# A change to a kernel

A Trainium2 kernel in raw Bass. Each change is traced through the code before it is run; then its result is given, and at the end why.

## The inputs

From the reference program:

~~~python
D_MODEL = 1024
BATCH = 1
SEQ = 512
DEPTH = 1
D_PLE = 256
HEAD_DIM = 64
ROPE_DIM = HEAD_DIM // 4
ROPE_THETA = 500000.0
N_HEADS_A = 8
N_HEADS_B = 8
WIDTH_A = N_HEADS_A * HEAD_DIM
WIDTH_B = N_HEADS_B * HEAD_DIM
N_IDX_HEADS = 8
IDX_DIM = 64
TOPK_MAX = 256
Q_BLOCK = 128
EPS = 1e-6
NEG = -1e30
SPLITS = (WIDTH_A, HEAD_DIM, HEAD_DIM, WIDTH_A,
          N_IDX_HEADS * IDX_DIM, IDX_DIM, N_IDX_HEADS,
          WIDTH_B, WIDTH_B, WIDTH_B, N_HEADS_B, WIDTH_B)
D_IN = sum(SPLITS)
ROPE_THETA_2 = 10000.0
BLOCK = 128
SWA_HEADS = 8
SWA_KV_HEADS = 2
SWA_GROUP = SWA_HEADS // SWA_KV_HEADS
WINDOW = 128
MLA_HEADS = 8
MLA_NOPE_DIM = 64
MLA_ROPE_DIM = 32
MLA_V_DIM = 64
MLA_QK_DIM = MLA_NOPE_DIM + MLA_ROPE_DIM
Q_LORA_RANK = 384
KV_LORA_RANK = 256
D_FF = -(-8 * D_MODEL // (3 * 256)) * 256
IN_WIDTH = int(sum(IN_SIZES))
IN_OFFSETS = [int(v) for v in np.cumsum(IN_SIZES)[:-1]]
_drawn_inputs = setup_inputs
def setup_inputs(seed=0):
    out = dict(first_inputs(seed))
    for name, value in second_inputs(seed + 1).items():
        if name != "x":
            out[name + "_2"] = value
    return out
def setup_inputs(seed=0):
    import zlib
    import numpy as np
    out = dict(_drawn_inputs(seed))
    spreads = {}
    factors = {'g_post': 4.427,
     'g_ple': 4.707,
     'mix_norm_g_2': 8.0,
     'swa_sinks_2': 182.463,
     'q_norm_g_2': 8.0,
     'kv_norm_g_2': 8.0,
     'ffn_norm_g_2': 5.708,
     'final_norm_g_2': 23.931}
    for name, (base, spread) in spreads.items():
        noise = np.random.default_rng([zlib.crc32(name.encode()), seed]).standard_normal(out[name].shape)
        drawn = base * np.exp(spread * noise) if base else spread * noise
        out[name] = __import__('jax').numpy.asarray(drawn.astype(out[name].dtype))
    for name, factor in factors.items():
        out[name] = (out[name] * factor).astype(out[name].dtype)
    return out
~~~

## The kernel

This version passes the check below. Parts that the changes do not touch are left out, as marked.

~~~python
from contextlib import ExitStack
import numpy as np
import concourse.bass as bass
from concourse import mybir
F32 = mybir.dt.float32
F32R = mybir.dt.float32r
BF16 = mybir.dt.bfloat16
ALU = mybir.AluOpType
ACT = mybir.ActivationFunctionType
P = 128
S = 512
NB = S // P
D = 1024
KD = D // P
DH = 64
H = 8
# ... lines 17 to 30 left out
SM_KI, SM_WI, SM_FB, SM_KA, SM_VA = 0, 64, 72, 80, 144
# ... lines 32 to 125 left out
        self.name, self.index = name, index
# ... lines 127 to 137 left out
NU = NB * H
# ... lines 139 to 156 left out
PT_W = NB * (NB + 1)
RING = 5
LAG_R, LAG_T, LAG_HI, LAG_LO, LAG_PV = 2, 4, 4, 5, 8
# ... lines 160 to 213 left out
def build(nc, dram, out):
    ctx = ExitStack()
    with ctx:
        def sb(name, shape, dt=F32):
            return ctx.enter_context(nc.sbuf_tensor(name, shape, dt))
        def sem(name):
            return ctx.enter_context(nc.semaphore(name))
        def place(name, offset, shape, dt=F32):
            with ExitStack() as st:
                if offset:
                    st.enter_context(nc.sbuf_tensor("below_" + name, [P, int(offset * 256)], F32))
                return st.enter_context(nc.sbuf_tensor(name, shape, dt))
        rT = sb("rT", [P, NB])
# ... lines 227 to 253 left out
        qiS = place("qiS", 40, [P, H, S], F32R)
# ... lines 255 to 272 stand in the diff
        qaS = place("qaS", 8, [P, H, S], F32R)
        gA, gB = place("gA", 115, [P, NB, S]), place("gB", 32, [P, NB, S])
        sgM = [place(f"sgM{i}", at, [P, NB, S]) for i, at in enumerate((123, 0, 8, 92))]
# ... lines 276 to 282 left out
        zH, zL = place("zH", 115, [P, NB, S], F32R), [place(f"zL{i}", at, [P, 2, S], F32R) for i, at in enumerate((16, 36))]
        z_hi1 = [t[:, j, :] for t in (zH, uH) for j in range(NB)]
        z_lo1 = [zL[j // 2][:, j % 2, :] for j in range(NB)] + [uL[:, j, :] for j in range(NB)]
        pT2 = place("pT2", 0, [P, 2, PT_W, P], F32R)
        tm2 = place("tm2", 16, [P, NB, S])
        sp2 = place("sp2", 24, [P, NB, H, P], F32R)
        sqS = place("sqS", 40, [P, H, S], F32R)
# ... lines 290 to 296 stand in the diff
        ql = place("ql", 92.5, [P, NB, QR])
        cqH, cqL = place("cqH", 28, [P, 3, S], F32R), place("cqL", 34, [P, 3, S], F32R)
        kvl = place("kvl", 88, [P, NB, KVR + MR])
# ... lines 300 to 306 stand in the diff
        sgN0, sgN1, sgN3 = place("sgN0", 115, [P, NB, S]), place("sgN1", 123, [P, NB, S]), place("sgN3", 28, [P, NB, S])
# ... lines 308 to 310 left out
        uH2, uL2 = place("uH2", 40, [P, KD, S], F32R), place("uL2", 56, [P, KD, S], F32R)
# ... lines 312 to 320 left out
        def tab(name):
            o, w = _C[name]
            return cst[:, o - P:o - P + w]
# ... lines 324 to 326 left out
        filled = [sem(f"filled{i}") for i in range(8)]
        emptied = [sem(f"emptied{i}") for i in range(8)]
        w_landed = [sem(f"w_landed{i}") for i in range(2)]
        w_hi_ready, w_lo_ready, w_used = sem("w_hi_ready"), sem("w_lo_ready"), sem("w_used")
        x_landed = [sem(f"x_landed{i}") for i in range(4)]
        gains_landed, cst_landed, small_landed, p_landed = sem("gains_landed"), sem("cst_landed"), sem("small_landed"), sem("p_landed")
        ones_ready, half_ready = sem("ones_ready"), sem("half_ready")
        sq_ready, sum_ready, rt_ready = sem("sq_ready"), sem("sum_ready"), sem("rt_ready")
        diag_ready = sem("diag_ready")
        a_hi_ready, a_lo_ready = sem("a_hi_ready"), sem("a_lo_ready")
        roped, kr_copied = sem("roped"), sem("kr_copied")
        logf_ready, cum_stored = sem("logf_ready"), sem("cum_stored")
        cum_landed = [sem(f"cum_landed{i}") for i in range(2)]
        lf_in, lf_ln = sem("lf_in"), sem("lf_ln")
        scored, idx_done, chosen = sem("scored"), sem("idx_done"), sem("chosen")
        qb_scaled = sem("qb_scaled")
        biased, exped = sem("biased"), sem("exped")
        u_mul, u_hi_ready, u_lo_ready = sem("u_mul"), sem("u_hi_ready"), sem("u_lo_ready")
        gate_ready = sem("gate_ready")
        split_hi, split_lo, v_lo_ready = sem("split_hi"), sem("split_lo"), sem("v_lo_ready")
        row_inv, scaled, sinked, p_hi = sem("row_inv"), sem("scaled"), sem("sinked"), sem("p_hi")
        pair_hi_ready, pair_lo_ready = sem("pair_hi_ready"), sem("pair_lo_ready")
        head_landed = [sem(f"head_landed{i}") for i in range(2)]
        mla_hi_ready, mla_lo_ready = sem("mla_hi_ready"), sem("mla_lo_ready")
        x_back, x_stored = sem("x_back"), sem("x_stored")
        sg_ready, z_ready = sem("sg_ready"), sem("z_ready")
        p_hi_ready, p_lo_ready = sem("p_hi_ready"), sem("p_lo_ready")
        x_new, y_ready = sem("x_new"), sem("y_ready")
        ql_sq, ql_r, ql_scaled = sem("ql_sq"), sem("ql_r"), sem("ql_scaled")
        c_hi_ready, c_lo_ready = sem("c_hi_ready"), sem("c_lo_ready")
        mk_ready = sem("mk_ready")
# ... lines 358 to 363 stand in the diff
            return ((tQ, tK)[part][:, :], (qbT, kbT)[part][:, 0, :], (tQ, tK)[part][:, :], (qbT, kbT)[part][:, 1, :])[j].bitcast(F32R)
        def pair_lo(part, j):
            return (qbT, kbT)[part][:, j, :].bitcast(F32R)
        def att_done(name):
            b, n = USE[name + ".o"][H - 1]
            return emptied[b], n + 1
# ... lines 370 to 372 left out
        def wait_emptied(eng, stage, i):
            b, n = USE[stage][i]
            eng.wait_ge(emptied[b], n + 1)
        def bank_of(stage, i):
            return bank[USE[stage][i][0]]
        def empties(ins, stage, i):
            ins.then_inc(emptied[USE[stage][i][0]], 1)
# ... lines 380 to 391 left out
        def p_views(a, i, pt, part):
            h, b = a.units[i]
            at = [p_place(a, h, kb, b) for kb in p_order(a, h, b)]
# ... lines 395 to 409 left out
        def _(sp_):
            sp_.dma_start(gv[:], dram["gains"]).then_inc(gains_landed, 16)
            xv = dram["xT"].rearrange("(k p) t -> p k t", p=P)
            def load(c):
# ... lines 414 to 418 left out
                for arr, r0, c0, w, off in ps:
                    src = dram[arr][0, r0:r0 + per * P, c0:c0 + w].rearrange("(k p) n -> p k n", p=P)
                    sp_.dma_start(v[:, :, off:off + w], src).then_inc(w_landed[c % 2], 16)
            def load_cum(h):
                sp_.dma_start(cB[:, h % 2, :], cum_dram[h:h + 1, :].broadcast_to([P, S])).then_inc(cum_landed[h % 2], 16)
            def stack_head(h):
# ... lines 425 to 427 left out
                hi, lo = ([f(p, h // 2)[r, :] for p in range(2)] for f in (pair_hi, pair_lo))
# ... lines 429 to 477 left out
        def _(pool):
# ... lines 479 to 493 left out
            def lo_quarter(c, q):
                n = CHUNKS[c][0] * CHUNKS[c][1] // 4
                at = slice(q * n, q * n + n)
                if q == 0:
                    pool.wait_ge(w_hi_ready, c + 1)
                ins = pool.tensor_tensor(out=w_lo[:, c % 2, at], in0=w_raw[:, c % 2, at],
# ... lines 500 to 519 left out
            def split_pair(j):
                for p, t in enumerate((qbT, kbT)):
                    pool.wait_ge(pair_hi_ready, 2 * j + p + 1)
                    pool.tensor_tensor(out=pair_lo(p, j), in0=t[:, j, :], in1=pair_hi(p, j).bitcast(F32),
                                       op=ALU.subtract).then_inc(pair_lo_ready, 1)
            def split_head(h):
                for p, (t, m_) in enumerate(((mqT, mQ), (mkT, mK))):
                    pool.wait_ge(mla_hi_ready, 2 * h + p + 1)
                    pool.tensor_tensor(out=m_[0:MQK, h % 2, 1, :], in0=t[0:MQK, h, :],
                                       in1=m_[0:MQK, h % 2, 0, :].bitcast(F32), op=ALU.subtract).then_inc(mla_lo_ready, 1)
# ... lines 530 to 545 left out
        def _(act):
            nxt = [0]
            def hi_through(c_end):
                for c in range(nxt[0], min(c_end + 1, len(CHUNKS))):
# ... lines 550 to 553 left out
                    act.activation(w_hi[:, c % 2, 0:n], w_raw[:, c % 2, 0:n], ACT.Copy).then_inc(w_hi_ready, 1)
# ... lines 555 to 558 left out
            def evac(stage, i, dst, src=None, scale=1.0):
                wait_filled(act, stage, i)
                src = bank_of(stage, i)[:] if src is None else src
                empties(act.activation(dst, src, ACT.Copy, scale=scale), stage, i)
            def square(n, j, src):
# ... lines 564 to 566 left out
                act.activation(sq[:, j % 2, :], src, ACT.Square).then_inc(sq_ready, 1)
# ... lines 568 to 571 left out
            def hi_half(c, q):
                n = CHUNKS[c][0] * CHUNKS[c][1] // 2
                at = slice(q * n, q * n + n)
# ... lines 575 to 584 left out
                act.activation(t, t, ACT.Silu).then_inc(gate_ready, 1)
            def gate_sigmoid(block, q):
# ... lines 587 to 601 stand in the diff
                            wait_filled(act, name + ".o", u // NB - 2)
                        wait_filled(act, name + ".t", u)
                        act.activation(p_views(a, u, pt, 0), t_view(a, u), ACT.Copy).then_inc(p_hi, 1)
                    if 0 <= i < NU:
                        h, b = a.units[i]
                        k0, k1 = a.keys(b)
                        s = sc_[:, i % RING, 0:(k1 - k0) * P]
                        act.wait_ge(biased, a.index * NU + i + 1)
                        act.activation(s, s, ACT.Exp, bias=nbias[:, i:i + 1], scale=scale,
                                       accum_out=sums[:, i:i + 1]).then_inc(exped, 1)
                        if name == "swa":
                            act.activation(rsum[:, i:i + 1], snk[:, 0, h:h + 1], ACT.Exp,
                                           bias=nbias[:, i:i + 1]).then_inc(sinked, 1)
                    for n, at in enumerate(SIDE_SPLIT[name]):
                        if at <= i < at + 2:
                            hi_half(UNITS[SIDE[name][1]][0] + n, i - at)
                    if name == "dsa" and i > NU:
                        silu((i - NU - 1) // NB, (i - NU - 1) % NB)
                    if name == "mla" and i > NU:
                        gate_sigmoid(2, i - NU - 1)
                    if SIDE_NEXT <= i < SIDE_NEXT + 2:
                        hi_half(UNITS[SIDE[name][1]][0] + 2, i - SIDE_NEXT)
            def split_high(tm_, st, n_roped):
                act.wait_ge(roped, n_roped)
# ... lines 626 to 631 stand in the diff
            act.wait_ge(gains_landed, 16)
            for j in range(KD):
                act.wait_ge(x_landed[j // 2], 16)
                act.activation(aH[:, j, :], xT[:, j, :], ACT.Copy, scale=gv[:, GV["pre"] + j:GV["pre"] + j + 1]).then_inc(a_hi_ready, 1)
# ... lines 636 to 651 left out
            hi_through(UNITS["sm"][0] + UNITS["sm"][1] + 1)
# ... lines 653 to 655 left out
                evac("qb", j, qbT[:, j, :])
            act.wait_ge(roped, 3)
# ... lines 658 to 664 stand in the diff
                if i >= RING:
                    act.wait_ge(idx_done, i - RING + 1)
                wait_filled(act, "idx", i)
                empties(act.activation(sp[:, i % RING, 0:nk], bank_of("idx", i)[:, 0:nk], ACT.Relu), "idx", i)
            ahead("kb")
            evac("cum", 0, cT[:, :], src=bank_of("cum", 0)[0:H, :], scale=-8.0)
            for j in range(NB):
                evac("kb", j, kbT[:, j, :])
# ... lines 673 to 681 stand in the diff
            split_high(tmA, spA, 4)
            hi_through(UNITS["m0"][0])
# ... lines 684 to 690 stand in the diff
                if i == 3:
                    hi_through(UNITS["m2"][0] + 1)
# ... lines 693 to 702 left out
            def sums_high(base, y, z_hi, next_y, next_w):
                for t in range(KD):
# ... lines 705 to 709 left out
                    act.activation(z_hi[t], y[:, t, :], ACT.Copy).then_inc(u_hi_ready, 1)
            sums_high(0, yA, z_hi1, "yb1", "wo0")
            for j in range(2):
                act.wait_ge(p_landed, 16)
                act.activation(pH[:, j, :], pr[:, j, :], ACT.Copy).then_inc(p_hi_ready, 1)
# ... lines 715 to 727 left out
            for j in range(KD):
                act.wait_ge(x_new, j + 1)
                act.activation(aH[:, j, :], xT[:, j, :], ACT.Copy).then_inc(a_hi_ready, 1)
# ... lines 731 to 750 left out
            for j in range(KD):
                act.wait_ge(x_new, 8 + j + 1)
                act.activation(aH[:, j, :], xT[:, j, :], ACT.Copy, scale=gv[:, GV["mix"] + j:GV["mix"] + j + 1]).then_inc(a_hi_ready, 1)
# ... lines 754 to 758 left out
            for b in range(NB):
                evac("sq", b, tm2[:, b, :], scale=rT[:, b:b + 1])
            ahead("skv")
            for b in range(NB):
                evac("skv", b, skv[:, b, :], src=bank_of("skv", b)[:, 0:256], scale=rT[:, b:b + 1])
            hi_through(UNITS["skv"][0] + UNITS["skv"][1] + 1)
            split_high(tm2, sp2, 4 + NB)
            act.wait_ge(roped, 4 + 2 * NB)
# ... lines 767 to 773 stand in the diff
                for b in range(NB):
                    evac(u, b, t[:, b, :], src=bank_of(u, b)[:, 0:full], scale=rT[:, b:b + 1])
# ... lines 776 to 782 left out
                act.activation(qs[:, n, 4:8], qs[:, n, 0:4], ACT.Sqrt, scale=1.0 / w, bias=EPS).then_inc(ql_r, 1)
            hi_through(UNITS["n0"][0] + 1)
            for stage, tiles, dst, g, base in (("t.cq", 3, cqH, "q", 0), ("t.ck", 2, ckH, "kv", 3)):
                for j in range(tiles):
# ... lines 787 to 793 stand in the diff
                for b in range(NB):
                    evac(f"uq{i}", b, uq[i][:, b, :], src=bank_of(f"uq{i}", b)[:, 0:QR])
            for i in range(2):
                ahead(f"ukv{i}")
                for b in range(NB):
# ... lines 799 to 811 stand in the diff
                act.activation(uH2[:, i, :], o[:, i % 4, :], ACT.Copy).then_inc(u_hi_ready, 1)
# ... lines 813 to 818 left out
            for j in range(KD):
# ... lines 820 to 822 left out
                act.activation(aH[:, j, :], xT[:, j, :], ACT.Copy, scale=gv[:, GV["ffn"] + j:GV["ffn"] + j + 1]).then_inc(a_hi_ready, 1)
# ... lines 824 to 826 left out
            for f in range(DFF // 256):
# ... lines 828 to 831 left out
                for j in range(2):
                    t = 2 * f + j
                    act.wait_ge(ff_prod, t + 1)
                    act.activation(fH[:, t, :], fg[:, j, :], ACT.Copy).then_inc(ff_hi, 1)
# ... lines 836 to 840 left out
            for b in range(NB):
# ... lines 842 to 845 left out
                act.activation(qs[:, 1, b:b + 1], qs[:, 0, b:b + 1], ACT.Sqrt, scale=1.0 / D, bias=EPS).then_inc(act_step, 1)
        @block.vector
        def _(dve):
            steps, ropes = [0], [0]
            def link(ins):
# ... lines 851 to 856 stand in the diff
                base = 8 * (n - 1)
# ... lines 858 to 862 left out
                else:
                    dve.wait_ge(sum_ready, base + j)
                    dve.tensor_tensor(out=ssum[:], in0=ssum[:], in1=sq[:, j % 2, :], op=ALU.add).then_inc(sum_ready, 1)
            def rms(n):
                wait_emptied(dve, f"norm{n}", 0)
                dve.reciprocal(rT[:], rT[:]).then_inc(rt_ready, 1)
# ... lines 869 to 875 left out
            def rope(x, shape, half, cos, sin, t0, t1):
# ... lines 877 to 882 left out
                dve.tensor_tensor(out=x2, in0=x2, in1=t1, op=ALU.add).then_inc(roped, 1)
# ... lines 884 to 896 left out
                rope(x, None, half, cos, sin, t0, t1)
# ... lines 898 to 907 stand in the diff
                        n = (k1 - k0) * P
                        if i >= RING:
                            wait_filled(dve, name + ".t", i - RING)
                        wait_filled(dve, name + ".l", i)
                        empties(dve.tensor_tensor_reduce(
                            out=sc_[:, i % RING, 0:n], in0=bank_of(name + ".l", i)[:, 0:n], in1=k_bias(h, b),
                            scale=1.0, scalar=-3e38, op0=ALU.add, op1=ALU.max, accum_out=mx[:, i:i + 1]),
                            name + ".l", i)
                    if LAG_R <= i < NU + LAG_R:
                        c = slice(i - LAG_R, i - LAG_R + 1)
                        dve.wait_ge(exped, a.index * NU + i - LAG_R + 1)
                        if name == "swa":
                            dve.wait_ge(sinked, i - LAG_R + 1)
                            link(dve.tensor_tensor(out=sums[:, c], in0=sums[:, c], in1=rsum[:, c], op=ALU.add))
                        dve.reciprocal(rsum[:, c], sums[:, c]).then_inc(row_inv, 1)
                    if 0 <= i < NU:
                        wait_emptied(dve, name + ".l", i)
                        if name == "swa":
                            dve.tensor_scalar(nbias[:, i:i + 1], mx[:, i:i + 1], -scale, snk[:, 1, h:h + 1],
                                              ALU.mult, ALU.min).then_inc(biased, 1)
# ... lines 928 to 934 stand in the diff
                                                  in1=p_views(a, u, pt, 0).bitcast(F32), op=ALU.subtract),
                                name + ".t", u)
                    if name == "fox" and i in PAIR_HI_AT:
                        split_pair(PAIR_HI_AT[i])
                    if name == "mla" and i < NU and i % NB == NB - 1 and i // NB + 2 < H:
                        split_head(i // NB + 2)
                    for j in range(NB):
                        if i == side_end(name, j) + 1:
                            gate_tile(SIDE[name][0], j, {"fox": gA[:, j, :], "dsa": gates1[j], "swa": gates2[j],
                                                         "mla": gates2[2 * NB + j]}[name])
# ... lines 945 to 953 left out
            def split_head(h):
                if h >= 2:
                    wait_filled(dve, "mla.l", NB * (h - 1) - 1)
                for t, m_ in ((mqT, mQ), (mkT, mK)):
                    dve.tensor_copy(m_[0:MQK, h % 2, 0, :], t[0:MQK, h, :]).then_inc(mla_hi_ready, 1)
            splits = [0]
            def split_low(tm_, st):
                for b in range(NB):
                    splits[0] += 1
                    dve.wait_ge(split_hi, splits[0])
                    dve.tensor_tensor(out=st[:, b, :, DH:P], in0=tm_[:, b, :].rearrange("p (h d) -> p h d", h=H),
                                      in1=st[:, b, :, 0:DH].bitcast(F32), op=ALU.subtract).then_inc(split_lo, 1)
            def twice_low(dst, hi, src):
                splits[0] += 2
                dve.wait_ge(split_hi, splits[0])
                for c in range(2):
                    dve.tensor_tensor(out=dst[:, :, c * DH:(c + 1) * DH], in0=src,
                                      in1=hi[:, :, c * DH:(c + 1) * DH].bitcast(F32), op=ALU.subtract).then_inc(split_lo, 1)
            def blend(base, names, y, part, z_hi, z_lo, gates):
                def low(t):
                    dve.wait_ge(u_hi_ready, 2 * base + 8 + t + 1)
                    dve.tensor_tensor(out=z_lo[t], in0=y[:, t, :], in1=z_hi[t].bitcast(F32),
                                      op=ALU.subtract).then_inc(u_lo_ready, 1)
                for half in range(2):
# ... lines 978 to 983 left out
                    for j in range(NB):
# ... lines 985 to 989 left out
                        dve.tensor_tensor(out=y[:, t, :], in0=y[:, t, :], in1=part[:, t % 2, :],
                                          op=ALU.add).then_inc(z_ready, 1)
# ... lines 992 to 995 left out
            for j in range(KD):
                dve.wait_ge(a_hi_ready, j + 1)
                dve.scalar_tensor_tensor(out=aL[:, j, :], in0=xT[:, j, :], scalar=gv[:, GV["pre"] + j:GV["pre"] + j + 1],
                                         in1=aH[:, j, :].bitcast(F32), op0=ALU.mult, op1=ALU.subtract).then_inc(a_lo_ready, 1)
# ... lines 1000 to 1003 left out
            dve.tensor_copy(diag16[:], tab("causal")[:, 3 * P:4 * P]).then_inc(half_ready, 1)
# ... lines 1005 to 1009 left out
            for b in range(NB):
                wait_emptied(dve, "sm", b)
# ... lines 1012 to 1014 left out
            dve.scalar_tensor_tensor(out=lf[:, 1, :], in0=lf[:, 0, :], scalar=-1.0, in1=lf[:, 0, :],
                                     op0=ALU.mult, op1=ALU.min).then_inc(lf_in, 1)
# ... lines 1017 to 1019 left out
            twice_low(kdI[:, 1], kdI[:, 0], sm[:, :, SM_KI:SM_KI + DH])
            link(dve.tensor_scalar(sm[:, :, SM_WI:SM_WI + H], sm[:, :, SM_WI:SM_WI + H], (H ** -0.5) * (DH ** -0.5),
                                   None, ALU.mult))
            link(dve.tensor_scalar(lf[:, 2, :], lf[:, 0, :], 0.0, None, ALU.min))
            for j in range(H):
                evac("t.qi", j, qiS[:, j, :])
# ... lines 1026 to 1032 stand in the diff
            for i in range(24):
                h, b = i // 3, 1 + i % 3
                lo, hi = span[b]
                dve_in = sp[:, i % RING, 0:hi - lo]
                w = sm[:, b, SM_WI + h:SM_WI + h + 1]
                wait_emptied(dve, "idx", i)
                if h == 0:
                    dve.tensor_scalar(sc[:, lo:hi], dve_in, w, None, ALU.mult).then_inc(idx_done, 1)
                else:
                    dve.wait_ge(idx_done, i - 2)
                    dve.scalar_tensor_tensor(out=sc[:, lo:hi], in0=dve_in, scalar=w, in1=sc[:, lo:hi],
                                             op0=ALU.mult, op1=ALU.add).then_inc(idx_done, 1)
            dve.wait_ge(idx_done, 24)
            for b in range(1, NB):
                lo, hi = span[b]
                ins = dve.tensor_tensor(out=sc[:, hi - P:hi], in0=sc[:, hi - P:hi], in1=tab("causal")[:, 3 * P:4 * P],
# ... lines 1049 to 1052 left out
            def top_rounds(n):
                for r in range(n):
                    for b in range(1, NB):
                        lo, hi = span[b]
                        ins = dve.max(out=m8[:, b - 1, :], in_=sc[:, lo:hi])
                    link(ins)
                    for b in range(1, NB):
                        lo, hi = span[b]
# ... lines 1061 to 1065 left out
            dve.wait_ge(cum_stored, 16)
            split_pair(0)
# ... lines 1068 to 1080 stand in the diff
            rope_blocks(tmA[:, :, :].rearrange("p b (h d) -> p b h d", h=H), H, 8, "1", rp)
            split_low(tmA, spA)
            top_rounds(TOPK // 8 - ROUNDS_FIRST - ROUNDS_NEXT)
            link(dve.tensor_scalar(sc[:], sc[:], TAKEN * 0.9, NEG, ALU.is_gt, ALU.mult))
# ... lines 1085 to 1091 stand in the diff
                if i >= 5:
                    gate_tile("m1", i - 5, gates1[NB + i - 5])
                if i < 8:
                    att, g = ((attA, gA), (attB, gB))[i // 4]
# ... lines 1096 to 1098 left out
                    mult(tmp[:, i % 2, :], att[:, i % 4, :], g[:, i % 4, :]).then_inc(u_mul, 1)
                if i >= 1:
                    dve.wait_ge(u_hi_ready, i)
                    dve.tensor_tensor(out=uL[:, i - 1, :], in0=tmp[:, (i - 1) % 2, :],
                                      in1=uH[:, i - 1, :].bitcast(F32), op=ALU.subtract).then_inc(u_lo_ready, 1)
# ... lines 1104 to 1106 left out
            for j in range(2):
                dve.wait_ge(p_hi_ready, j + 1)
                dve.tensor_tensor(out=pL[:, j, :], in0=pr[:, j, :], in1=pH[:, j, :].bitcast(F32),
                                  op=ALU.subtract).then_inc(p_lo_ready, 1)
            def residual(n, gname, after, gnext):
                for j in range(9):
                    if j < 8:
# ... lines 1114 to 1116 left out
                        dve.tensor_tensor(out=xT[:, j, :], in0=xT[:, j, :], in1=tmp[:, j % 2, :],
                                          op=ALU.add).then_inc(x_new, 1)
# ... lines 1119 to 1122 left out
            def low_x(n, j, gnext):
                dve.wait_ge(a_hi_ready, 8 * n + j + 1)
                g = 1.0 if gnext is None else gv[:, GV[gnext] + j:GV[gnext] + j + 1]
                dve.scalar_tensor_tensor(out=aL[:, j, :], in0=xT[:, j, :], scalar=g, in1=aH[:, j, :].bitcast(F32),
                                         op0=ALU.mult, op1=ALU.subtract).then_inc(a_lo_ready, 1)
# ... lines 1128 to 1132 left out
            for t in range(9):
                if t < 8:
                    wait_emptied(dve, f"e{t // 4}", t % 4)
                    wait_emptied(dve, f"pg{t // 4}", t % 4)
                    mult(oT[:, t, :], sg[:, t % 2, :], eT[:, t, :]).then_inc(y_ready, 1)
# ... lines 1138 to 1147 left out
            for b in range(NB):
                wait_emptied(dve, "skv", b)
                rope_block(skv[:, b, 0:2 * DH].rearrange("p (h d) -> p h d", h=2), b, 2, 32, "2", rp2)
            split_low(tm2, sp2)
# ... lines 1152 to 1158 stand in the diff
                evac("t.sk", j, skS[:, j // 2, j % 2, :])
            for n, (t, w) in enumerate(((ql, QR), (kvl, KVR))):
                dve.wait_ge(ql_r, n + 1)
                link(dve.reciprocal(qs[:, n, 4:8], qs[:, n, 4:8]))
                for b in range(NB):
                    dve.tensor_scalar(t[:, b, 0:w], t[:, b, 0:w], qs[:, n, 4 + b:5 + b], None,
                                      ALU.mult).then_inc(ql_scaled, 1)
            rope_blocks(kvl[:, :, KVR:KVR + MR].rearrange("p b (h d) -> p b h d", h=1), 1, 16, "3", rp2)
            for stage, tiles, hi, lo, g, base in (("t.cq", 3, cqH, cqL, "q", 0), ("t.ck", 2, ckH, ckL, "kv", 3)):
                for j in range(tiles):
                    dve.wait_ge(c_hi_ready, base + j + 1)
                    empties(dve.scalar_tensor_tensor(
# ... lines 1171 to 1177 stand in the diff
                for b in range(NB):
                    kr = kvl[:, b, KVR:KVR + MR].rearrange("p (o d) -> p o d", o=1).broadcast_to([P, 4, MR])
                    ins = dve.tensor_copy(mk[i][:, b, :, DH:MQK], kr)
# ... lines 1181 to 1183 left out
            for i in range(2):
# ... lines 1185 to 1187 left out
                rope_blocks(uq4[:, :, :, DH:MQK], 4, 16, "3", rp3)
            for i in range(2):
                for b in range(NB):
# ... lines 1191 to 1198 stand in the diff
                if i == 0:
                    wait_emptied(dve, "t.mq0", 3)
                    wait_emptied(dve, "t.mk0", 3)
# ... lines 1202 to 1208 stand in the diff
                o = (oA, oB)[i // 4]
                dve.wait_ge(u_hi_ready, 16 + i + 1)
                dve.tensor_tensor(out=uL2[:, i, :], in0=o[:, i % 4, :], in1=uH2[:, i, :].bitcast(F32),
                                  op=ALU.subtract).then_inc(u_lo_ready, 1)
# ... lines 1213 to 1223 left out
            for f in range(DFF // 256):
# ... lines 1225 to 1229 left out
                for j in range(2):
# ... lines 1231 to 1234 left out
                    mult(fg[:, j, :], fg[:, j, :], fu[:, j, :]).then_inc(ff_prod, 1)
                for j in range(2):
                    t = 2 * f + j
                    dve.wait_ge(ff_hi, t + 1)
                    dve.tensor_tensor(out=fL[:, t, :], in0=fg[:, j, :], in1=fH[:, t, :].bitcast(F32),
                                      op=ALU.subtract).then_inc(ff_lo, 1)
# ... lines 1241 to 1245 left out
            for step in range(NB + 1):
                if step < NB:
                    for half in range(2):
# ... lines 1249 to 1252 left out
                        ins = dve.tensor_tensor(out=part, in0=bank_of("down", i)[:], in1=part, op=ALU.add)
                    ins.then_inc(fin_sq, 1)
                if step >= 1:
# ... lines 1256 to 1258 left out
                    dve.scalar_tensor_tensor(out=xr[:, b, :], in0=xr[:, b, :], scalar=qs[:, 1, 4 + b:5 + b], in1=gfin[:],
                                             op0=ALU.mult, op1=ALU.mult).then_inc(fin_ready, 1)
        @block.tensor
        def _(pe):
# ... lines 1263 to 1333 left out
            def attention(name, scores, values, sc_, pt, v_stage=None):
                a = ATT[name]
                for i in range(NU + LAG_PV + 1):
# ... lines 1337 to 1352 left out
                    if LAG_T <= i < NU + LAG_T:
# ... lines 1354 to 1356 left out
                        pe.wait_ge(scaled, a.index * NU + u + 1)
                        o = open_bank(name + ".t", u)
                        for at, kb in enumerate(p_order(a, h, b)):
                            src = sc_[:, u % RING, (kb - k0) * P:(kb - k0 + 1) * P]
                            ins = pe.transpose(o[:, at * P:(at + 1) * P], src, ident[:])
                        fills(ins, name + ".t", u)
                    if i >= LAG_PV + NB - 1 and (i - LAG_PV + 1) % NB < 2:
# ... lines 1364 to 1370 left out
                        o = bank_of(name + ".o", h)
                        for kb in ((0, 3), (1, 2))[half]:
# ... lines 1373 to 1382 stand in the diff
                side(name, side_count(name, NU + LAG_PV), 2 * SIDE_ALL)
# ... lines 1384 to 1404 left out
            pe.wait_ge(split_lo, NB)
            for j in range(H):
                turn_tile("t.qi", j, lambda b: spI[:, b, j, :].bitcast(F32))
            pe.wait_ge(split_lo, NB + 2)
# ... lines 1409 to 1420 left out
            pe.wait_ge(split_lo, NB + 4)
# ... lines 1422 to 1425 left out
            for jb in range(NB):
                ins = pe.matmul(o[0:H, :], lf[:, 3, jb * H:(jb + 1) * H], tab("cum")[:, (3 - jb) * P:(3 - jb) * P + S],
                                start=(jb == 0), stop=(jb == NB - 1))
            fills(ins, "cum", 0)
            gemm("kb", aH, aL, False)
# ... lines 1431 to 1444 stand in the diff
            side("dsa", 0, SIDE_FIRST["dsa"])
# ... lines 1446 to 1452 stand in the diff
                gemm(u, uH, uL, False, u_from(None, 4 * (n % 2)), k_first=4 * (n % 2))
# ... lines 1454 to 1464 left out
            spread(4)
# ... lines 1466 to 1475 stand in the diff
            pe.wait_ge(ql_scaled, 4)
            for j in range(3):
                turn_tile("t.cq", j, lambda b: ql[:, b, j * P:(j + 1) * P])
            side("swa", 4, SIDE_FIRST["swa"])
# ... lines 1480 to 1483 left out
                wait_emptied(pe, "t.sq", j)
# ... lines 1485 to 1491 stand in the diff
                    turn_tile(f"t.mq{i}", j, lambda b: uq[i][:, b, j * MQK:(j + 1) * MQK], rows=MQK)
            def turn_mk(i):
                pe.wait_ge(kr_copied, 2)
                pe.wait_ge(mk_ready, 4 * i + 4)
                for j in range(4):
                    turn_tile(f"t.mk{i}", j, lambda b: mk[i][:, b, j, :], rows=MQK)
# ... lines 1498 to 1506 left out
            side("mla", 8, 12)
            turn_mk(1)
            side("mla", 12, 16)
            for j in range(4):
                wait_emptied(pe, "t.mk1", j)
            def mla_scores(h, qs_, ks_):
# ... lines 1513 to 1519 stand in the diff
                gemm(f"wp{n}", z_hi, z_lo, False, u_from(None, 24))
# ... lines 1521 to 1554 left out
def kernel(**inputs):
# ... lines 1556 to 1566 left out
    dram = {n: nc.dram_tensor(f"in_{n}", a.shape, mybir.dt.from_np(a.dtype), kind="ExternalInput").ap()
# ... lines 1568 to 1572 left out
~~~

## The check

Each version is built for the chip and then run in the instruction-level simulator with its race detector on. The run must end, and the outputs must be finite and agree with the reference within bounds. A version can fail by a data race, a semaphore race, a deadlock, NaN or inf, wrong values, a read of memory that it has not written, or a refusal by the build. The simulator fills memory that was never written with NaN and refuses most reads of bytes that still belong to an earlier tile.

## Change 1, to the kernel above

~~~diff
--- before.py
+++ after.py
@@ -255,18 +255,19 @@
         kiS = place("kiS", 56, [P, 2, S], F32R)
         kdI = place("kdI", 60, [P, 2, NB, P], F32R)
         kaS = place("kaS", 64, [P, 2, S], F32R)
-        vaS = place("vaS", 68, [P, 2, NB, P], F32R)
+        vaS = place("vaS", 68, [P, NB, 2, DH], F32R)
         sm = place("sm", 94, [P, NB, SM_W])
         rp = place("rp", 104, [P, 2, 256])
         sc = place("sc", 72, [P, 9 * P])
         sp = place("sp", 78, [P, RING, S])
         attB = place("attB", 90, [P, NB, S])
+        low_rows, low_rows2 = place("low_rows", 88, [DH, S]), place("low_rows2", 60, [DH, S])
         attA = place("attA", 98, [P, NB, S])
         cT = place("cT", 102, [H, S])
         qbT, kbT = place("qbT", 0, [P, NB, S]), place("kbT", 8, [P, NB, S])
         fQ, fK = place("fQ", 16, [P, 2, S], F32R), place("fK", 20, [P, 2, 2, S], F32R)
         tQ, tK = place("tQ", 102, [P, S]), place("tK", 104, [P, S])
-        vbS = place("vbS", 28, [P, 2, NB, S], F32R)
+        vbS = place("vbS", 28, [P, NB, H, 2, DH], F32R)
         pT = place("pT", 44, [P, 2, PT_W, P], F32R)
         cB = place("cB", 98, [P, 2, S])
         tmA = place("tmA", 0, [P, NB, S])
@@ -290,7 +291,7 @@
         skv = place("skv", 56, [P, NB, 256])
         kd2 = place("kd2", 60, [P, 2, 2, NB, P], F32R)
         skS = place("skS", 68, [P, 2, 2, S], F32R)
-        vsS = place("vsS", 76, [P, 2, 2, NB, P], F32R)
+        vsS = place("vsS", 76, [P, 2, NB, 2, DH], F32R)
         sc2 = place("sc2", 92.5, [P, RING, S])
         oA = place("oA", 102.5, [P, NB, S])
         rp2, rp3 = place("rp2", 102.5, [P, 2, 256]), place("rp3", 98.5, [P, 2, 256])
@@ -300,7 +301,7 @@
         ckH, ckL = place("ckH", 20, [P, 2, S], F32R), place("ckL", 24, [P, 2, S], F32R)
         mk = [place(f"mk{i}", 6 * i, [P, NB, 4, MQK]) for i in range(2)]
         uq = [place(f"uq{i}", 92.5 - 80.5 * i, [P, NB, QR]) for i in range(2)]
-        mvS = place("mvS", 44, [P, 2, NB, H, DH], F32R)
+        mvS = place("mvS", 44, [P, NB, H, 2, DH], F32R)
         mqT, mkT = place("mqT", 60, [P, H, S]), place("mkT", 76, [P, H, S])
         mQ, mK = place("mQ", 28, [P, 2, 2, S], F32R), place("mK", 36, [P, 2, 2, S], F32R)
         oB = place("oB", 20, [P, NB, S])
@@ -358,6 +359,7 @@
         ff_act, ff_prod, ff_hi, ff_lo = sem("ff_act"), sem("ff_prod"), sem("ff_hi"), sem("ff_lo")
         fin_ready, fin_sq, fin_rms, stored = sem("fin_ready"), sem("fin_sq"), sem("fin_rms"), sem("stored")
         dve_step, act_step = sem("dve_step"), sem("act_step")
+        rows_moved = sem("rows_moved")
         x_dram = nc.dram_tensor("x_scratch", (P, KD * S), F32, kind="Internal").ap()
         cum_dram = nc.dram_tensor("cum_scratch", (H, S), F32, kind="Internal").ap()
         def pair_hi(part, j):
@@ -587,15 +589,16 @@
                 wait_emptied(act, ("m", "n")[block - 1] + str(q // NB), q % NB)
                 t = (gates1, gates2)[block - 1][q]
                 act.activation(t, t, ACT.Sigmoid).then_inc(sg_ready, 1)
-            def exps(name, sc_, pt, att):
+            def exps(name, sc_, pt, rows):
                 a = ATT[name]
                 scale = MQK ** -0.5 if name == "mla" else DH ** -0.5
                 for i in range(NU + LAG_PV + 1):
                     if i > LAG_PV and (i - LAG_PV) % NB == 0:
                         h = (i - LAG_PV) // NB - 1
-                        r = slice(DH * (h % 2), DH * (h % 2) + DH)
+                        if h:
+                            wait_emptied(act, name + ".o", h - 1)
                         wait_filled(act, name + ".o", h)
-                        empties(act.activation(att[r, h // 2, :], bank_of(name + ".o", h)[r, :], ACT.Copy), name + ".o", h)
+                        act.activation(rows[:, :], bank_of(name + ".o", h)[DH:P, :], ACT.Copy).then_inc(rows_moved, 1)
                     if LAG_HI <= i < NU + LAG_HI:
                         u = i - LAG_HI
                         if u % NB == 0 and u >= 2 * NB:
@@ -626,6 +629,8 @@
                 for b in range(NB):
                     act.activation(st[:, b, :, 0:DH], tm_[:, b, :].rearrange("p (h d) -> p h d", h=H),
                                    ACT.Copy).then_inc(split_hi, 1)
+            def once_high(dst, src):
+                act.activation(dst, src, ACT.Copy).then_inc(split_hi, 1)
             def twice_high(dst, src):
                 for c in range(2):
                     act.activation(dst[:, :, c * DH:(c + 1) * DH], src, ACT.Copy).then_inc(split_hi, 1)
@@ -658,7 +663,7 @@
             twice_high(kdI[:, 0], sm[:, :, SM_KI:SM_KI + DH])
             wait_filled(act, "t.ki", 1)
             twice_high(kdI[:, 0], sm[:, :, SM_KA:SM_KA + DH])
-            twice_high(vaS[:, 0], sm[:, :, SM_VA:SM_VA + DH])
+            once_high(vaS[:, :, 0, :], sm[:, :, SM_VA:SM_VA + DH])
             for i in range(24):
                 h, b = i // 3, 1 + i % 3
                 nk = (b + 1) * P
@@ -673,9 +678,10 @@
             ahead("vb")
             for b in range(NB):
                 wait_filled(act, "vb", b)
-                act.activation(vbS[:, 0, b, :], bank_of("vb", b)[:], ACT.Copy, scale=rT[:, b:b + 1]).then_inc(split_hi, 1)
+                act.activation(vbS[:, b, :, 0, :], bank_of("vb", b)[:].rearrange("p (h d) -> p h d", h=H), ACT.Copy,
+                               scale=rT[:, b:b + 1]).then_inc(split_hi, 1)
             hi_through(UNITS["ga"][0] + 1)
-            exps("fox", sp, pT, attB)
+            exps("fox", sp, pT, low_rows)
             for b in range(NB):
                 evac("qa", b, tmA[:, b, :], scale=rT[:, b:b + 1])
             hi_through(UNITS["gb"][0] + 1)
@@ -684,7 +690,7 @@
             for j in range(H):
                 evac("t.qa", j, qaS[:, j, :])
             hi_through(UNITS["m0"][0] + 1)
-            exps("dsa", sp, pT, attA)
+            exps("dsa", sp, pT, low_rows)
             for i in range(8):
                 act.wait_ge(u_mul, i + 1)
                 act.activation(uH[:, i, :], tmp[:, i % 2, :], ACT.Copy).then_inc(u_hi_ready, 1)
@@ -767,7 +773,7 @@
             for kv in range(2):
                 twice_high(kd2[:, kv, 0], skv[:, :, kv * DH:(kv + 1) * DH])
             for kv in range(2):
-                twice_high(vsS[:, 0, kv], skv[:, :, (2 + kv) * DH:(3 + kv) * DH])
+                once_high(vsS[:, kv, :, 0, :], skv[:, :, (2 + kv) * DH:(3 + kv) * DH])
             for n, (u, t, w) in enumerate((("ql", ql, QR), ("kvl", kvl, KVR))):
                 ahead(u)
                 full = CHUNKS[UNITS[u][0]][1]
@@ -787,7 +793,7 @@
                     wait_filled(act, stage, j)
                     act.activation(dst[:, j, :], bank_of(stage, j)[:], ACT.Copy,
                                    scale=gv[:, GV[g] + j:GV[g] + j + 1]).then_inc(c_hi_ready, 1)
-            exps("swa", sc2, pT2, oA)
+            exps("swa", sc2, pT2, low_rows2)
             wait_emptied(act, "swa.t", NU - 1)
             for i in range(2):
                 ahead(f"uq{i}")
@@ -799,13 +805,13 @@
                     src = bank_of(f"ukv{i}", b)[:].rearrange("p (h d) -> p h d", h=4)
                     wait_filled(act, f"ukv{i}", b)
                     act.activation(mk[i][:, b, :, 0:DH], src[:, :, 0:DH], ACT.Copy).then_inc(mk_ready, 1)
-                    act.activation(mvS[:, 0, b, 4 * i:4 * i + 4, :], src[:, :, DH:2 * DH], ACT.Copy).then_inc(split_hi, 1)
+                    act.activation(mvS[:, b, 4 * i:4 * i + 4, 0, :], src[:, :, DH:2 * DH], ACT.Copy).then_inc(split_hi, 1)
             hi_through(UNITS["n2"][0] + 1)
             for i in range(2):
                 for j in range(4):
                     evac(f"t.mk{i}", j, mkT[0:MQK, 4 * i + j, :], src=bank_of(f"t.mk{i}", j)[0:MQK, :])
             wait_emptied(act, "t.mq1", 3)
-            exps("mla", sc2, pT2, oB)
+            exps("mla", sc2, pT2, low_rows2)
             for i in range(8):
                 o = (oA, oB)[i // 4]
                 act.wait_ge(*att_done("swa" if i < 4 else "mla"))
@@ -851,6 +857,10 @@
                 steps[0] += 1
                 ins.then_inc(dve_step, 1)
                 dve.wait_ge(dve_step, steps[0])
+            def once_low(dst, hi, src):
+                splits[0] += 1
+                dve.wait_ge(split_hi, splits[0])
+                dve.tensor_tensor(out=dst, in0=src, in1=hi.bitcast(F32), op=ALU.subtract).then_inc(split_lo, 1)
             def mult(o, a, b):
                 return dve.tensor_tensor(out=o, in0=a, in1=b, op=ALU.mult)
             def add_sq(n, j):
@@ -898,10 +908,16 @@
             def evac(stage, i, dst, src=None):
                 wait_filled(dve, stage, i)
                 empties(dve.tensor_copy(dst, bank_of(stage, i)[:] if src is None else src), stage, i)
-            def softmax(name, sc_, pt, k_bias):
+            def softmax(name, sc_, pt, k_bias, rows, att):
                 a = ATT[name]
                 scale = MQK ** -0.5 if name == "mla" else DH ** -0.5
-                for i in range(NU + LAG_LO):
+                for i in range(NU + LAG_PV + 2):
+                    if i > LAG_PV + 1 and (i - LAG_PV - 1) % NB == 0:
+                        h = (i - LAG_PV - 1) // NB - 1
+                        dve.wait_ge(rows_moved, a.index * H + h + 1)
+                        empties(dve.tensor_tensor(out=att[DH * (h % 2):DH * (h % 2) + DH, h // 2, :],
+                                                  in0=bank_of(name + ".o", h)[0:DH, :], in1=rows[:, :], op=ALU.add),
+                                name + ".o", h)
                     if 0 <= i < NU:
                         h, b = a.units[i]
                         k0, k1 = a.keys(b)
@@ -928,7 +944,7 @@
                         else:
                             dve.tensor_scalar(nbias[:, i:i + 1], mx[:, i:i + 1], -scale, None,
                                               ALU.mult).then_inc(biased, 1)
-                    if i >= LAG_LO:
+                    if LAG_LO <= i < NU + LAG_LO:
                         u = i - LAG_LO
                         dve.wait_ge(p_hi, a.index * NU + u + 1)
                         empties(dve.tensor_tensor(out=p_views(a, u, pt, 1), in0=t_view(a, u),
@@ -1026,7 +1042,7 @@
             for j in range(2):
                 evac("t.ki", j, kiS[:, j, :])
             twice_low(kdI[:, 1], kdI[:, 0], sm[:, :, SM_KA:SM_KA + DH])
-            twice_low(vaS[:, 1], vaS[:, 0], sm[:, :, SM_VA:SM_VA + DH])
+            once_low(vaS[:, :, 1, :], vaS[:, :, 0, :], sm[:, :, SM_VA:SM_VA + DH])
             dve.wait_ge(lf_ln, 1)
             dve.tensor_tensor(out=lf[:, 3, :], in0=lf[:, 2, :], in1=lf[:, 1, :], op=ALU.subtract).then_inc(logf_ready, 1)
             span = {1: (0, 2 * P), 2: (2 * P, 5 * P), 3: (5 * P, 9 * P)}
@@ -1068,13 +1084,14 @@
             for b in range(NB):
                 splits[0] += 1
                 dve.wait_ge(split_hi, splits[0])
-                empties(dve.scalar_tensor_tensor(out=vbS[:, 1, b, :], in0=bank_of("vb", b)[:], scalar=rT[:, b:b + 1],
-                                                 in1=vbS[:, 0, b, :].bitcast(F32), op0=ALU.mult, op1=ALU.subtract), "vb", b)
+                empties(dve.scalar_tensor_tensor(out=vbS[:, b, :, 1, :], in0=bank_of("vb", b)[:].rearrange("p (h d) -> p h d", h=H),
+                                                 scalar=rT[:, b:b + 1], in1=vbS[:, b, :, 0, :].bitcast(F32),
+                                                 op0=ALU.mult, op1=ALU.subtract), "vb", b)
             def fox_bias(h, b):
                 if b == 0:
                     dve.wait_ge(cum_landed[h % 2], 16 * (h // 2 + 1))
                 return cB[:, h % 2, 0:(b + 1) * P]
-            softmax("fox", sp, pT, fox_bias)
+            softmax("fox", sp, pT, fox_bias, low_rows, attB)
             top_rounds(ROUNDS_NEXT)
             for b in range(NB):
                 wait_emptied(dve, "qa", b)
@@ -1085,7 +1102,8 @@
             for j in range(NB):
                 gate_tile("gb", j, gB[:, j, :])
             softmax("dsa", sp, pT,
-                    lambda h, b: tab("causal")[:, 3 * P:4 * P] if b == 0 else sc[:, span[b][0]:span[b][1]])
+                    lambda h, b: tab("causal")[:, 3 * P:4 * P] if b == 0 else sc[:, span[b][0]:span[b][1]],
+                    low_rows, attA)
             dve.wait_ge(*att_done("fox"))
             dve.wait_ge(*att_done("dsa"))
             for i in range(9):
@@ -1152,7 +1170,7 @@
             for kv in range(2):
                 twice_low(kd2[:, kv, 1], kd2[:, kv, 0], skv[:, :, kv * DH:(kv + 1) * DH])
             for kv in range(2):
-                twice_low(vsS[:, 1, kv], vsS[:, 0, kv], skv[:, :, (2 + kv) * DH:(3 + kv) * DH])
+                once_low(vsS[:, kv, :, 1, :], vsS[:, kv, :, 0, :], skv[:, :, (2 + kv) * DH:(3 + kv) * DH])
             for j in range(H):
                 evac("t.sq", j, sqS[:, j, :])
             for j in range(4):
@@ -1171,7 +1189,7 @@
                         out=lo[:, j, :], in0=bank_of(stage, j)[:], scalar=gv[:, GV[g] + j:GV[g] + j + 1],
                         in1=hi[:, j, :].bitcast(F32), op0=ALU.mult, op1=ALU.subtract), stage, j)
             dve.wait_ge(x_stored, 16)
-            softmax("swa", sc2, pT2, lambda h, b: tab("band")[:, P:2 * P] if b == 0 else tab("band"))
+            softmax("swa", sc2, pT2, lambda h, b: tab("band")[:, P:2 * P] if b == 0 else tab("band"), low_rows2, oA)
             dve.wait_ge(*att_done("swa"))
             wait_emptied(dve, "swa.t", NU - 1)
             for i in range(2):
@@ -1191,8 +1209,8 @@
                     splits[0] += 1
                     dve.wait_ge(split_hi, splits[0])
                     src = bank_of(f"ukv{i}", b)[:].rearrange("p (h d) -> p h d", h=4)
-                    empties(dve.tensor_tensor(out=mvS[:, 1, b, 4 * i:4 * i + 4, :], in0=src[:, :, DH:2 * DH],
-                                              in1=mvS[:, 0, b, 4 * i:4 * i + 4, :].bitcast(F32), op=ALU.subtract), f"ukv{i}", b)
+                    empties(dve.tensor_tensor(out=mvS[:, b, 4 * i:4 * i + 4, 1, :], in0=src[:, :, DH:2 * DH],
+                                              in1=mvS[:, b, 4 * i:4 * i + 4, 0, :].bitcast(F32), op=ALU.subtract), f"ukv{i}", b)
             for i in range(2):
                 for j in range(4):
                     evac(f"t.mq{i}", j, mqT[0:MQK, 4 * i + j, :], src=bank_of(f"t.mq{i}", j)[0:MQK, :])
@@ -1202,7 +1220,8 @@
                     for h in range(2):
                         split_head(h)
             wait_emptied(dve, "t.mk1", 3)
-            softmax("mla", sc2, pT2, lambda h, b: tab("causal")[:, (3 - b) * P:4 * P])
+            softmax("mla", sc2, pT2, lambda h, b: tab("causal")[:, (3 - b) * P:4 * P], low_rows2, oB)
+            dve.wait_ge(*att_done("mla"))
             for i in range(8):
                 if i >= 4:
                     gate_tile("n3", i - 4, gates2[3 * NB + i - 4])
@@ -1373,10 +1392,10 @@
                             q0, q1 = a.queries(kb)
                             cols = slice(q0 * P, q1 * P)
                             at = p_place(a, h, kb, q0)
-                            for m, (vp, pp) in enumerate(((0, 0), (0, 1), (1, 0))):
-                                probs = pt[:, pp, at:at + q1 - q0, :].rearrange("p k q -> p (k q)")
-                                ins = pe.matmul(o[:, cols], values(h, kb, vp), probs,
-                                                start=(kb == 0 and m == 0), stop=(kb == 2 and m == 2),
+                            for part_ in range(2):
+                                probs = pt[:, part_, at:at + q1 - q0, :].rearrange("p k q -> p (k q)")
+                                ins = pe.matmul(o[:, cols], values(h, kb).rearrange("p c d -> p (c d)"), probs,
+                                                start=(kb == 0 and part_ == 0), stop=(kb == 2 and part_ == 1),
                                                 skip_group_check=True)
                         if half == 1:
                             fills(ins, name + ".o", h)
@@ -1431,14 +1450,14 @@
             gemm("vb", aH, aL, True)
             side("fox", 0, SIDE_FIRST["fox"])
             attention("fox", stacked(lambda h: fQ[:, h % 2, :], lambda h, m: fK[:, h % 2, m, :]),
-                      lambda h, kb, m: vbS[:, m, kb, (h // 2) * P:(h // 2 + 1) * P], sp, pT, "vb")
+                      lambda h, kb: vbS[:, kb, h, :, :], sp, pT, "vb")
             first = UNITS["gb"][0]
             for k in range(CHUNKS[first][0]):
                 for j in range(NB):
                     part("gb", first, j, aH, aL, False, None, 0, k, k + 1)
             for j in range(H):
                 if j == 0:
-                    pe.wait_ge(split_lo, 2 * NB + 6)
+                    pe.wait_ge(split_lo, 2 * NB + 5)
                 turn_tile("t.qa", j, lambda b: spA[:, b, j, :].bitcast(F32))
                 if j % 2:
                     part("gb", first + 1, j // 2, aH, aL, False, None, 0, 0, CHUNKS[first + 1][0])
@@ -1446,7 +1465,7 @@
             for j in range(H):
                 wait_emptied(pe, "t.qa", j)
             attention("dsa", stacked(lambda h: qaS[:, h, :], lambda h, m: kaS[:, m, :]),
-                      lambda h, kb, m: vaS[:, m, kb, :], sp, pT)
+                      lambda h, kb: vaS[:, kb, :, :], sp, pT)
             for n in range(2, 4):
                 gemm(f"m{n}", aH, aL, False)
             for n, u in enumerate(("ya0", "yb0", "ya1", "yb1")):
@@ -1466,10 +1485,10 @@
             gemm("skv", aH, aL, True)
             gemm("ql", aH, aL, True)
             gemm("kvl", aH, aL, True)
-            pe.wait_ge(split_lo, 3 * NB + 6)
+            pe.wait_ge(split_lo, 3 * NB + 5)
             for j in range(H):
                 turn_tile("t.sq", j, lambda b: sp2[:, b, j, :].bitcast(F32))
-            pe.wait_ge(split_lo, 3 * NB + 10)
+            pe.wait_ge(split_lo, 3 * NB + 9)
             for j in range(4):
                 turn_tile("t.sk", j, lambda b: kd2[:, j // 2, j % 2, b, :].bitcast(F32))
             side("swa", 0, 4)
@@ -1485,7 +1504,7 @@
             for j in range(4):
                 wait_emptied(pe, "t.sk", j)
             attention("swa", stacked(lambda h: sqS[:, h, :], lambda h, m: skS[:, h // 4, m, :]),
-                      lambda h, kb, m: vsS[:, m, h // 4, kb, :], sc2, pT2)
+                      lambda h, kb: vsS[:, h // 4, kb, :, :], sc2, pT2)
             def turn_mq(i):
                 pe.wait_ge(roped, 6 + 2 * NB + i)
                 for j in range(4):
@@ -1513,7 +1532,7 @@
                 q, k = mQ[0:MQK, h % 2], mK[0:MQK, h % 2]
                 return ((q[:, 0, qs_], k[:, 0, ks_]), (q[:, 0, qs_], k[:, 1, ks_]), (q[:, 1, qs_], k[:, 0, ks_]))
             attention("mla", mla_scores,
-                      lambda h, kb, m: mvS[:, m, kb, 2 * (h // 2):2 * (h // 2) + 2, :].rearrange("p h d -> p (h d)"), sc2, pT2, "ukv1")
+                      lambda h, kb: mvS[:, kb, h, :, :], sc2, pT2, "ukv1")
             for n, u in enumerate(("za0", "zb0", "za1", "zb1")):
                 gemm(u, uH2, uL2, False, u_from(None, 16 + 4 * (n % 2)), k_first=4 * (n % 2))
             for n in range(2):
~~~

### Trace

1. Hunks in order.
- Layouts: `vaS` [P,NB,2,DH], `vbS` [P,NB,H,2,DH], `vsS` [P,2,NB,2,DH], `mvS` [P,NB,H,2,DH]. Hi and lo now sit side by side.
- New buffers `low_rows` at 88 KiB and `low_rows2` at 60 KiB, [64,512] fp32, 2 KiB each. New semaphore `rows_moved`.
- ACT `exps`: copies bank rows 64:128 into `rows`, increments `rows_moved`, waits emptied(".o", h-1), no longer empties ".o".
- `once_high`/`once_low` replace `twice_*` for `vaS` and `vsS`: fewer `split_hi`/`split_lo` increments. `vbS` and `mvS` writes re-indexed.
- DVE `softmax`: loop extended to NU+LAG_PV+2, adds bank rows 0:64 and `rows` into `att`, empties ".o". The low-P step is bounded. `att_done("mla")` wait added.
- PE: two PV matmuls in place of three. `split_lo` constants 2NB+5, 3NB+5, 3NB+9. New `values` lambdas.

2. Sizes. `vaS` drops from 4 KiB to 2 KiB (68–70), `vsS` from 8 KiB to 4 KiB (76–80). `vbS` and `mvS` stay at 16 KiB. No growth.

3. `split_lo` counts. spI gives 4, ki gives 6, ka gives 8, vaS gives 9 (formerly 10), spA gives 13 = 2NB+5. sp2 gives 17 = 3NB+5, kd2 gives 21 = 3NB+9. The waits NB+2 and NB+4 precede the change. PE reads `vaS` in dsa after the wait for 13, so its low half is complete. `vsS` low halves are counts 22 and 23, followed on DVE by the t.sq and t.sk evacuations on which PE waits, as before. `split_hi` loses one increment per call on ACT and `splits[0]` loses one on DVE, so the two agree. The printed constants match.

4. PV arithmetic. lhsT is [128 keys, (hi 64 | lo 64)], contiguous in all four layouts. Rows 0:64 of the output hold Vhi·(Phi+Plo), rows 64:128 hold Vlo·(Phi+Plo). Their sum is V·P. `start` is on kb 0, part 0, the first matmul issued, and `stop` on kb 2, part 1, the last. The add writes `att[64*(h%2):..., h//2, :]`, the same rows the old copy filled. Values are right.

5. Operand legality. The add has one PSUM input and one SBUF input, both from partition 0, with output from partition 0 or 64. The Trainium skill, VectorE: DVE Perf Modes, restricts differing start quadrants for two SBUF inputs, and its hold model includes outputs in another quadrant. The ACT copy reads partitions 64:128 and writes 0:64; whether ScalarE accepts that shift, the Trainium skill does not say. This stays a small refusal risk.

6. `rows_moved` and bank ordering. NU=32, LAG_PV=8. ACT copies head h at i=12+4h: 12, 28 for h=4, 40 for h=7, the last trip of range(41). DVE adds at i=13+4h: 13, 29, 41, the last trip of range(42). Eight increments per attention; the wait `a.index*H+h+1` follows the same pattern as `exped`. DVE reads the bank after ACT's copy completes, so no bank conflict arises. ACT overwrites `rows` for head h only after emptied(".o", h-1), DVE's add. Within one attention the handshake is closed.

7. Deadlock? ACT at i=16 needs DVE's trip 13, which needs ACT's trip 12. DVE at trip 13 needs `rows_moved` 1, needing PE's fill of head 0 at i=12 (i=11 is half 0), which needs the low P of unit 3 from DVE's trip 8. All earlier. PE reopening an ".o" bank now waits for DVE at 13+4h rather than ACT at 12+4h; DVE's trips up to there need nothing from PE later than its trip 12+4h. The bank table is left out, but ".o" for h+1 opens at 15+4h at the earliest. No cycle shows.

8. Readers of `att`, now written by DVE. `att_done` is the emptied count of head 7, now raised by DVE's last add. DVE waits on `att_done` for fox, dsa, swa and, newly, mla; ACT waits `att_done` before reading oA/oB. Counts on `emptied` are still one per use, and DVE empties in program order.

9. Does `low_rows` (88–90 KiB) overlap something live? `sp` is 78–88 and `attB` 90–98, so it fills a gap. `kvl` at 88 and `sgM[3]` at 92 belong to other phases or other bytes. Reuse from fox to dsa: ACT's h=0 copy in dsa has no emptied wait, but it follows `biased` waits fed by DVE instructions issued after the last fox add, and DVE waits `att_done`-style links (`link` in `top_rounds`) in between. Ordered, as far as printed placements show.

10. Does `low_rows2` (60–62 KiB) overlap something live in swa? `kd2` is 60–68, read by PE transposes t.sk, with PE waiting emptied(t.sk) before the attention. ACT's first copy waits filled("swa.o", 0), later on PE. `sqS` is 40–56, `skv` 56–60, `skS` 68–76, `vsS` 76–80. Free. `mqT` (60–76) is written by DVE after `att_done("swa")`, so after the last swa add.

11. Does it overlap something live in mla? `mqT` is [P,8,512] fp32 at 60 KiB, 2 KiB per head, so 60–62 is exactly `mqT[:, 0, :]`. Readers of head 0: DVE `split_head(0)` copies `mqT[0:96, 0, :]` before the softmax, and Pool's `split_head(0)` reads it for the low half, incrementing `mla_lo_ready`. Heads 2–7, split during the loop, lie at 64 KiB and above; head 1 at 62–64. ACT's first write waits filled("mla.o", 0). That follows PE's head 0 scores, which read `mQ` low half, and so need `mla_lo_ready`; that wait line is left out, but it belongs to the passing version. The overwrite therefore follows both reads of head 0. `mvS` 44–60 and `oB` 20–28 are clear. After mla, `uL2` (56–72) covers 60–62 at i=2; DVE writes it after the new `dve.wait_ge(*att_done("mla"))`, which closes the write-after-read against the last add.

12. Writers into `att` bytes. `attA` (98–106) overlaps `cB`, `tQ`, `rp` of earlier phases; `oA` overlaps `rp2`. The writer moves from ACT to DVE but still follows filled(".o", h) through `rows_moved`, so it inherits every earlier ordering and is later. The old ACT evacuation also ordered ACT's later writes after PE's PV; the new copy keeps `wait_filled`. ACT writes after `exps` no longer imply a finished `att`; among them are those to `tmA`, `uH`, `uq`: `uq[0]` at 92.5–98.5 and `mk` at 0–12 miss `oA` and `low_rows2`. `uH` follows `u_mul`, after `att_done`. `uH2` follows `att_done("swa")` only for i<4: it is 40–48, overlapping `mvS` from 44 at i=2, but ACT's last copy already waited for PE's final PV fill.

13. Weighing. Counts agree, the handshake is closed and values follow. The riskiest new access is ACT's write of `low_rows2` over `mqT[:, 0, :]`, closed by `wait_filled(act, name + ".o", h)` behind Pool's split. Residual risks are the partition-shifting copy and unprinted placements. The forecast is a pass.

Verdict before the run: it passes the check (chance of passing: 77 in 100).

### Result

The version passed the check. It also gave the right result on a Trainium2 chip.

## Why change 1 passed

A near version failed with a data race:

~~~text
RaceCondition: Single-core race (core 0)
WRITE(uL2) without proper synchronization with prior op READ(low_rows2) which is DVE instruction #1246, but this WRITE is only synchronized with DVE instructions through #1245.
Prior Instruction I-5115 : DVE TensorTensor wait:S[rows_moved]>=32 out=[dt.float32@oB_set+132608:[[2048, 64], [1, 512]]] in=[dt.float32@bank0_set:[[512, 64], [1, 512]], dt.float32@low_rows2_set:[[512, 64], [1, 512]]] op=AluOpType.add  update:S[emptied0]++1
[cut]
~~~

From that version to this one:

~~~diff
--- before.py
+++ after.py
@@ -1222,4 +1222,5 @@
             wait_emptied(dve, "t.mk1", 3)
             softmax("mla", sc2, pT2, lambda h, b: tab("causal")[:, (3 - b) * P:4 * P], low_rows2, oB)
+            dve.wait_ge(*att_done("mla"))
             for i in range(8):
                 if i >= 4:
~~~

The change places the 2 KiB scratch `low_rows2` at 60 KiB, bytes that other tensors use before and after, and moves the last step of each attention from ACT to DVE. The last mla add reads `low_rows2`; the message prints it as I-5115, waiting on `rows_moved` >= 32 (4 attentions of 8 heads) and writing `oB`. `uL2` is placed at 56 with 2 KiB per j, so `uL2[:, 2, :]` covers 60–62 KiB, the only slice of `uL2` that overlaps `low_rows2`. Its wait on `u_hi_ready` runs through ACT, which for i<4 waits on `att_done("swa")` and, from `exps`, on the mla adds only up to head 6. The message shows that write synchronized with DVE through #1245, one short of the add, #1246.

The rule comes from the message: for the race detector, queue order does not order a later DVE write after an earlier DVE instruction's read of the same bytes; this pair needs a wait or an explicit drain. The line `dve.wait_ge(*att_done("mla"))` waits on the `emptied` increment attached to that add, so every `uL2` write follows it. The original kernel had no `low_rows2` and ACT emptied ".o", so no such read existed.

The Trainium skill, VectorE: DVE Perf Modes, measures a stale same-engine read after a write and says one intervening DVE op removes it; it does not cover write after read. Two `uL2` subtracts stand in between; no chip run of the near version is shown.

The trace in hindsight. Step 11 decided it: it found `uL2` over `low_rows2` at i=2 and named the new wait, but step 13 ranked the `mqT` overwrite as riskier. The pass and the chip result settle step 5's doubt about the partition-shifting ACT copy. Steps 7, 9 and 11 rested on left-out lines (the bank table, placements, PE's `mla_lo_ready` wait); step 9's `link` argument was loose. The counts 13, 17, 21 and the trips 12+4h and 13+4h recount correctly.

To carry over. When a change adds a scratch buffer over reused SBUF bytes and gives it a new last reader, find the next tensor written over those bytes and check that a semaphore wait covers that read, even when reader and writer are both on VectorE.
